# A change to a kernel

A Trainium2 kernel in Tile. Each change is traced through the code before it is run; then its result is given, and at the end why.

## The inputs

From the reference program:

~~~python
D_MODEL = 1024
BATCH = 1
SEQ = 2048
DEPTH = 1
HEAD_DIM = 64
SSM_WIDTH = 3 * D_MODEL // 8
FFT_WIDTH = D_MODEL // 4
ATT_WIDTH = D_MODEL - SSM_WIDTH - FFT_WIDTH
SSM_GROUP = 16
SSM_GROUPS = SSM_WIDTH // SSM_GROUP
SSM_STATE = 64
FFT_HEADS = FFT_WIDTH // HEAD_DIM
N_Q_HEADS = ATT_WIDTH // HEAD_DIM
N_KV_HEADS = 2
GQA_GROUP = N_Q_HEADS // N_KV_HEADS
KV_WIDTH = N_KV_HEADS * HEAD_DIM
IN_WIDTH = SSM_WIDTH + FFT_WIDTH + ATT_WIDTH + 2 * KV_WIDTH
WINDOW = 128
BLOCK = 128
KV_SPAN = 3 * BLOCK
D_FF = ((8 * D_MODEL // 3 + 255) // 256) * 256
DT_MIN = 1e-3
DT_MAX = 1e-1
RMS_EPS = 1e-6
NEG_INF = -1e30
kernel_name = 'hybrid_s5_fnet_swa_convffn_encoder'
_drawn_inputs = setup_inputs
def setup_inputs(seed: int = 0) -> dict:
    key = jax.random.key(seed)
    ks = iter(jax.random.split(key, 32))
    nrm = lambda shape, scale: scale * jax.random.normal(next(ks), shape, jnp.float32)
    L, D, G, P = DEPTH, D_MODEL, SSM_GROUPS, SSM_STATE
    lam_im_base = jnp.pi * jnp.arange(P, dtype=jnp.float32)
    return {
        'x': nrm((BATCH, SEQ, D), 1.0),
        'c': nrm((BATCH, D), 1.0),
        'w_ada': nrm((L, D, 6 * D), 0.5 * D ** -0.5),
        'b_ada': nrm((L, 6 * D), 0.01),
        'g_pre_mix': 1.0 + nrm((L, D), 0.05),
        'g_post_mix': 1.0 + nrm((L, D), 0.05),
        'g_pre_ffn': 1.0 + nrm((L, D), 0.05),
        'g_post_ffn': 1.0 + nrm((L, D), 0.05),
        'w_in': nrm((L, D, IN_WIDTH), D ** -0.5),
        'lam_re': -0.5 + nrm((L, 2, G, P), 0.01),
        'lam_im': lam_im_base + nrm((L, 2, G, P), 0.01),
        'log_dt': jax.random.uniform(next(ks), (L, 2, G), jnp.float32,
                                     minval=math.log(DT_MIN), maxval=math.log(DT_MAX)),
        'b_re': nrm((L, 2, G, P, SSM_GROUP), (2 * SSM_GROUP) ** -0.5),
        'b_im': nrm((L, 2, G, P, SSM_GROUP), (2 * SSM_GROUP) ** -0.5),
        'c_re': nrm((L, G, SSM_GROUP, P), (2 * P) ** -0.5),
        'c_im': nrm((L, G, SSM_GROUP, P), (2 * P) ** -0.5),
        'd_skip': nrm((L, SSM_WIDTH), 1.0),
        'w_glu': nrm((L, SSM_WIDTH, SSM_WIDTH), SSM_WIDTH ** -0.5),
        'w_fft': nrm((L, FFT_HEADS, HEAD_DIM, HEAD_DIM), HEAD_DIM ** -0.5),
        'sink': nrm((L, N_Q_HEADS), 1.0),
        'w_out': nrm((L, D, D), D ** -0.5),
        'w_up': nrm((L, D, 2 * D_FF), D ** -0.5),
        'conv_w': nrm((L, 3, 2 * D_FF), 3 ** -0.5),
        'conv_b': nrm((L, 2 * D_FF), 0.01),
        'w_down': nrm((L, D_FF, D), D_FF ** -0.5),
    }
def setup_inputs(seed=0):
    import zlib
    import numpy as np
    out = dict(_drawn_inputs(seed))
    spreads = {}
    factors = {'b_ada': 3.643,
     'g_post_ffn': 2.819,
     'lam_re': 64.0,
     'log_dt': 24.76,
     'b_re': 22.984,
     'b_im': 23.968,
     'conv_b': 8.0,
     'lam_im': 8.0,
     'c_re': 8.0,
     'c_im': 8.0}
    for name, (base, spread) in spreads.items():
        noise = np.random.default_rng([zlib.crc32(name.encode()), seed]).standard_normal(out[name].shape)
        drawn = base * np.exp(spread * noise) if base else spread * noise
        out[name] = __import__('jax').numpy.asarray(drawn.astype(out[name].dtype))
    for name, factor in factors.items():
        out[name] = (out[name] * factor).astype(out[name].dtype)
    return out
~~~

## The kernel

This version passes the check below. Parts that the changes do not touch are left out, as marked.

~~~python
import math
from contextlib import ExitStack
import numpy as np
import concourse.bass as bass
import concourse.tile as tile
from concourse import mybir
F32 = mybir.dt.float32
F16 = mybir.dt.float16
I32 = mybir.dt.int32
AF = mybir.ActivationFunctionType
ALU = mybir.AluOpType
X = mybir.AxisListType.X
P = 128
T = 2048
KD = 8
NFF = 22
UB = 1028
SW = 256.0
SA = 16.0
ISC = 1.0 / (SW * SA)
DELTA = 8e-6
# ... lines 22 to 25 left out
TP1 = 6.28125
TP2 = 1.9340515136718750e-3
TP3 = float(2 * math.pi - 6.28125 - 1.9340515136718750e-3)
PI_SAFE = 3.1415925
SIN_C = [(-1.0) ** k / math.factorial(2 * k + 1) for k in range(6, 0, -1)]
# ... lines 31 to 39 stand in the diff
    def set(self, t, val=None):
        self.t, self.val, self.done = t, val, True
class Sem:
    def __init__(self, n):
        self.free = [0.0] * n
    def give(self, t, n=1):
        self.free += [t] * n
        self.free.sort()
class Sched:
    def __init__(self):
        self.clk = {}
        self.procs = []
        self.fresh = []
# ... lines 53 to 59 stand in the diff
            try:
                r = p[2].send(val)
            except StopIteration:
                return False
            p[3] = r
            if r[0] == "w":
                if r[1].done:
                    val = r[1].t
                    continue
            elif r[0] == "acq":
                sem, n = r[1], r[2]
                if len(sem.free) >= n + (r[3] if len(r) > 3 else 0):
                    got, sem.free = sem.free[:n], sem.free[n:]
                    val = got[-1]
                    continue
            return True
    def run(self):
        while True:
            moved = True
            while moved:
# ... lines 80 to 86 left out
                for p in list(self.procs):
                    r = p[3]
                    if r[0] == "w" and r[1].done:
                        val = r[1].t
                    elif r[0] == "acq" and len(r[1].free) >= r[2] + (r[3] if len(r) > 3 else 0):
                        n = r[2]
                        val = r[1].free[n - 1]
# ... lines 94 to 102 left out
            for p in self.procs:
                r = p[3]
                if r[0] in ("w", "acq"):
                    continue
                st = max(self.clk.get(r[0], 0.0), r[2])
                if best is None or st < best[0] - 1e-9:
                    best = (st, p)
            assert best is not None, ("emission is stuck", [(p[1], p[2].__qualname__, p[3]) for p in self.procs])
# ... lines 111 to 116 stand in the diff
    n = 1
    for d in ap.shape[1:]:
        n *= d
    return n
class Builder:
# ... lines 122 to 125 left out
    NORM_SLACK = 2.0
# ... lines 127 to 130 left out
    def __init__(self, tc, ctx, A, O):
        self.tc, self.nc, self.A, self.O = tc, tc.nc, A, O
        nc = self.nc
        self.V, self.S, self.G, self.PE, self.SP = nc.vector, nc.scalar, nc.gpsimd, nc.tensor, nc.sync
        self.n = 0
        self.cpool = ctx.enter_context(tc.tile_pool(name="cst", bufs=1))
        self.pool = ctx.enter_context(tc.tile_pool(name="main", bufs=1))
# ... lines 138 to 143 stand in the diff
        return f"{s}_{self.n}"
    def u(self, shape, dt=F32):
        full = UB * 4 // (2 if dt == F16 else 4)
        cnt = int(np.prod(shape))
        assert cnt <= full, (shape, dt)
        t = self.pool.tile([P, full], dt, tag="u", name=self.nm("u"), bufs=self.UNITS)
        return self.shape(t[:, :cnt], shape)
# ... lines 151 to 158 left out
    def const(self, shape, dt=F32, name="c"):
        return self.cpool.tile(list(shape), dt, name=self.nm(name))
    def dt(self, shape, dt):
        return self.dram.tile(list(shape), dt, name=self.nm("d"))
    def dma(self, t, out, in_, rows=None):
        nbytes = out.shape[0] * cols(out) * (2 if out.dtype == F16 else 4)
        t = yield ("Q", max(0.5, nbytes / 340e3), t)
        self.SP.dma_start(out, in_)
        return t + 2.0
    def act(self, t, out, in_, func, **kw):
        t = yield ("A", 0.2 + 0.00084 * cols(out), t)
        self.S.activation(out, in_, func, **kw)
        return t + self.LAT
    def tt(self, t, out, a, b, op, eng="V"):
        t = yield (eng, 0.07 + (0.00105 if eng == "V" else 0.0022) * cols(out), t)
        (self.V if eng == "V" else self.G).tensor_tensor(out, a, b, op)
        return t + self.LAT
    def ts(self, t, out, a, s1, s2, op0, op1=None, eng="V"):
        t = yield (eng, 0.12 + (0.0008 if eng == "V" else 0.001) * cols(out), t)
        e = self.V if eng == "V" else self.G
        if op1 is None:
            e.tensor_scalar(out, a, s1, s2, op0)
        else:
            e.tensor_scalar(out, a, s1, s2, op0, op1)
        return t + self.LAT
    def stt(self, t, out, a, s, b, op0, op1):
        t = yield ("V", 0.13 + 0.00105 * cols(out), t)
        self.V.scalar_tensor_tensor(out, a, s, b, op0, op1)
        return t + self.LAT
# ... lines 188 to 199 left out
    def mm(self, t, ops):
        c = 0.0
        for o, a, b, _, _ in ops:
            n = cols(o)
            c += max(0.426, 0.001676 * n) if a.dtype == F32 else max(0.056, 0.000422 * n)
        t = yield ("PE", c, t)
        for o, a, b, st, sp in ops:
            self.PE.matmul(o, a, b, start=st, stop=sp)
        return t + self.LAT if sp else t
    def mm3(self, t, out, w, rhs, first=True, last=True):
        (wh, wl), (rh, rl) = w, rhs
        return self.mm(t, [(out, wh, rh, first, False), (out, wl, rh, False, False), (out, wh, rl, False, last)])
    def wstream(self, items, q, lead, raw):
        for (src, n), f in zip(items, q):
            t = yield ("acq", lead, 1)
            tr = yield ("acq", raw, 1)
            wf = self.u([n, P])
            w = self.u([2, n, P], F16)
            t = yield from self.dma(max(t, tr), wf, src.rearrange("p (k m) -> p k m", k=n))
            t = yield from self.act(t, w[:, HI], wf, AF.Copy, scale=SW)
            t = yield from self.stt(t, w[:, LO], wf, SW, w[:, HI], ALU.mult, ALU.subtract)
            raw.give(t)
            f.set(t, w)
    def weights(self, items, lead, raw=2, prio=0):
        q = [Fut() for _ in items]
# ... lines 225 to 234 stand in the diff
        self.bank["m"].give(t)
        t = yield from self.stt(t, r, s, 1.5, r, ALU.add, ALU.mult)
        return t
    def mod_scale(self, slots):
        A = self.A
        self.a1 = self.const([P, 8])
        g16, b1 = self.const([P, 8]), self.const([P, 8])
        one, row = self.const([1, 1]), self.const([1, 512])
# ... lines 243 to 245 left out
        t0 = yield from self.ts(t, b1, self.bada[:, 8:16], 1.0, None, ALU.add)
        for h in range(2):
            o = slice(4 * h, 4 * h + 4)
            ws = []
            for q in range(4):
                ta = yield ("acq", slots, 1)
                w = self.u([2, 512])
                ta = yield from self.dma(ta, w, A["w_ada0"][h, q].rearrange("p (a b) -> p a b", a=2))
# ... lines 254 to 269 left out
    def mod_shift(self, slots):
        A = self.A
        self.s1, mod = self.const([P, 8]), self.const([P, 8])
# ... lines 273 to 275 left out
        for k in range(8):
# ... lines 277 to 287 left out
            ta = yield ("w", self.f_a1[k // 4])
            self.f_as[k].set(max(t, ta))
    def setup(self):
        A = self.A
        self.ones, self.ccol = self.const([P, P]), self.const([P, 8])
        self.bada, self.gains = self.const([P, 48]), self.const([P, 4, 8])
        yield from self.mset(0, self.ones, 1.0 / 1024)
        t = yield from self.dma(0, self.ccol, A["c_col"])
        t = yield from self.dma(0, self.bada, A["b_ada"])
        t = yield from self.dma(0, self.gains, A["gains"])
        self.f_cst.set(t)
        self.par, self.sgn = self.const([P, 3, 48]), self.const([P, 1])
        t = yield from self.dma(0, self.par, A["s5par"])
        t = yield from self.dma(0, self.sgn, A["sgn"])
        self.f_par.set(t)
# ... lines 303 to 309 stand in the diff
            t = yield ("V", 1.2, t)
            V.tensor_tensor_reduce(out=w, in0=w, in1=self.crep, op0=ALU.mult, op1=ALU.add, scale=1.0, scalar=0.0,
# ... lines 312 to 318 stand in the diff
        t = yield from self.tt(t1, self.a2, self.a2, self.gains[:, 2], ALU.mult)
        self.f_modr.set(t)
    def affine_split(self, t, x, r, a, b, hi, lo):
        t = yield from self.stt(t, x, x, a, r, ALU.mult, ALU.mult)
        t = yield from self.act(t, hi, x, AF.Identity, bias=b)
        t = yield from self.stt(t, lo, x, b, hi, ALU.add, ALU.subtract)
        return t
    def affine_split2(self, t, x, r, a, b, hi, lo):
        t = yield from self.tt(t, x, x, r, ALU.mult, eng="G")
        t = yield from self.act(t, hi, x, AF.Identity, scale=a, bias=b)
# ... lines 329 to 331 left out
    def norm_x(self, c, slots):
        t0 = yield ("acq", slots, 1)
# ... lines 334 to 336 left out
        for q in range(4):
            x = self.u([2, 512])
            tx.append((yield from self.dma(t0, x, self.A["x"][:, 2 * q:2 * q + 2, c * 512:(c + 1) * 512])))
            xs.append(x)
        sq, ts_ = [], []
        for q in range(4):
            sq.append(self.u([2, 512]))
            t = yield from self.act(tx[q], sq[q], xs[q], AF.Square)
            if q % 2:
                ts_.append((yield from self.tt(t, sq[q - 1], sq[q - 1], sq[q], ALU.add, eng="G" if c and q == 1 else "V")))
        acc = sq[0]
# ... lines 348 to 354 stand in the diff
                ta = yield ("w", self.f_as[k])
                ta = yield from (self.affine_split2 if k % 2 else self.affine_split)(
                    max(tr, ta), xs[q][:, k % 2], rt[:, 0], self.a1[:, k:k + 1], self.s1[:, k:k + 1],
# ... lines 358 to 372 stand in the diff
                                AF.Copy, scale=ISC)
        self.bank["s"].give(t)
        if c % 2 == 1:
            k0 = (c // 2) * 128
            for g in range(8):
                t1 = yield from self.dma(t, self.ud[:, m * 8 + g, k0:k0 + 128].rearrange("(t c) k -> c t k", c=16),
                                         us[16 * g:16 * g + 16])
            if c == 3:
                done.set(t1)
    def ustream(self):
        wq, lead = self.weights([(self.A["w_in"][m], 8) for m in range(3)], 3, 1)
        self.ud = self.dt([P, 24, 256], F32)
        self.f_ud = [Fut() for _ in range(3)]
# ... lines 386 to 389 left out
        for c in range(4):
            if c % 2 == 0:
                us = [self.u([8, P]) for _ in range(3)]
            if c == 0:
                tb = yield ("acq", self.bank["s"], 3)
                pss = [self.ps("s") for _ in range(3)]
                for k in range(8):
                    th = yield ("w", self.f_h[k][0])
# ... lines 398 to 406 left out
    def zstream(self):
        A = self.A
# ... lines 409 to 411 left out
        wq = dict(zip(order[:7], wall))
# ... lines 413 to 416 left out
        for i in range(0, 16, 4):
# ... lines 418 to 420 left out
            for j in range(4):
                o = ps[:, j * P:(j + 1) * P]
                tk = slice(j * P, (j + 1) * P)
                for k in range(8):
                    th = yield ("w", self.f_h[k][i // 4])
# ... lines 426 to 432 left out
        st, fs = [self.u([T], F16) for _ in range(2)], [Fut() for _ in range(4)]
        for c in range(4):
            ps, t = yield from self.ztile(wq[5].val, wq[5].t, c)
            sl = slice(c * 512, (c + 1) * 512)
# ... lines 437 to 439 left out
        for m in range(3):
            t = yield from self.q_tile(m, wq[6 + m], 0)
            lead.give(t)
        for m in (3, 4):
            yield ("w", wq[m])
            w = wq[m].val
            st = [self.u([1024]) for _ in range(2)]
            fs = [Fut() for _ in range(4)]
            for c in range(4):
                ps, t = yield from self.ztile(w, wq[m].t, c)
                self.sc.spawn(self.f_evac(t, ps, st[c // 2][:, (c % 2) * 512:(c % 2) * 512 + 512], fs[c]))
            lead.give(t)
# ... lines 452 to 467 stand in the diff
    def hl_evac(self, t, ps, hi, lo, sc, done, tag="z"):
        t = yield from self.act(t, hi, ps, AF.Copy, scale=sc)
        t = yield from self.stt(t, lo, ps, sc, hi, ALU.mult, ALU.subtract)
        self.bank[tag].give(t)
        done.set(t)
    def store2(self, fs, src, dst, done):
        for f in fs:
            yield ("w", f)
        t = max(f.t for f in fs)
        for s, d in zip(src, dst):
            t1 = yield from self.dma(t, d, s)
# ... lines 479 to 512 left out
    def s5_consts(self):
        A = self.A
        M, ADD, SUB = ALU.mult, ALU.add, ALU.subtract
# ... lines 516 to 525 left out
        par = self.par
        are, aim, ldt = (par[:, i] for i in range(3))
        rr, mag, rs, rc, x0, x1, x2 = (sm[:, i] for i in range(7))
        dt, nr, qr, qi, inv, t0, t1 = (sn[:, i] for i in range(7))
        tw = sn[:, 7:11]
        PR, PI = self.pw[:, 0], self.pw[:, 1]
# ... lines 532 to 558 left out
        for i, tc_, ts_, eng in ((1, t1c, t1s, "V"), (2, t2c, t2s, "G")):
# ... lines 560 to 586 left out
        for dst, src in ((braw, A["b"][0]), (bswp, A["b"][1]), (cc[:, 0], A["cc"][0]), (cc[:, 1], A["cc"][1]),
                         (self.ident, A["ident"]), (self.perm, A["perm"]), (self.id16, A["ident"][0:16, 0:16]),
                         (self.dsk, A["d_skip"])):
# ... lines 590 to 607 left out
        for ts_ in (t1s, t2s):
# ... lines 609 to 612 left out
        self.yd = self.dt([P, 24, 256], F32)
        self.f_s5c.set(t)
    def phasors(self, t, tc_, ts_, i, rc, rs, mag, tw8, eng, done):
        M = ALU.mult
# ... lines 617 to 627 left out
    def s5_prep(self, slots):
        V, S, PE = self.V, self.S, self.PE
        t0 = yield ("w", self.f_s5c)
        for b in range(12):
# ... lines 632 to 634 left out
            PR, PI = self.pw[:, 0], self.pw[:, 1]
# ... lines 636 to 705 left out
    def s5_chain(self):
# ... lines 707 to 711 left out
        M, ADD, SUB = ALU.mult, ALU.add, ALU.subtract
        while True:
# ... lines 714 to 721 left out
            XA, XB = self.ps("s"), self.ps("s")
# ... lines 723 to 783 left out
        fe, fo, d = self.u([2, 1028], F16), self.u([2, 1028], F16), self.u([1025])
        t1 = yield from self.tt(t, d[:, 1:1024], lo_[:, 1:1024], rev, ALU.subtract)
        yield from self.mset(t, d[:, 0:1], 0.0)
        t = yield from self.tt(t1, lo_[:, 1:1024], lo_[:, 1:1024], rev, ALU.add)
        for src, dst, tt_ in ((d[:, :1024], fo, t1), (lo_, fe, t)):
# ... lines 789 to 793 left out
    def fft_w(self):
        A = self.A
        wf = self.const([P, 2, 64])
# ... lines 797 to 825 left out
    def fft_chan(self, m, ab, fab, done):
# ... lines 827 to 829 left out
        t0 = max(self.f_cw.t, self.f_fold[m].t)
        fe, fo = self.f_fold[m].val
        for i, f in ((0, fe), (1, fo)):
            dst = self.u([2, 8, P], F16)
            ab.append(dst)
            w = self.cw[i]
            for par in range(2):
# ... lines 837 to 839 left out
                for j in range(4):
                    tk = slice(par + 256 * j, par + 256 * j + 255, 2)
                    t = yield from self.mm3(t, ps[:, j * P:(j + 1) * P], (f[:, HI, tk], f[:, LO, tk]),
                                            (w[:, HI, m], w[:, LO, m]))
                sl = slice(4 * par, 4 * par + 4)
                self.sc.spawn(self.hl_evac(t, ps.rearrange("p (a b) -> p a b", a=4), dst[:, HI, sl],
                                           dst[:, LO, sl], 1.0 / SW, fab[2 * i + par]), 2)
        tb = yield ("acq", self.bank["z"], 1)
# ... lines 848 to 854 left out
        done.set(t, a10)
    def fft(self):
        NS = 16.0 / (SW * SA * 8.0 * math.sqrt(2048.0))
        q, lead = [Fut() for _ in range(4)], Sem(2)
        self.sc.spawn(self.dft_stream(q, lead), 3)
        ab = [[] for _ in range(2)]
        fab = [[Fut() for _ in range(4)] for _ in range(2)]
        fa = [Fut() for _ in range(2)]
        for m in range(2):
            self.sc.spawn(self.fft_chan(m, ab[m], fab[m], fa[m]), 2)
# ... lines 865 to 871 stand in the diff
            for par in range(2):
                j = 2 * i + par
                td = yield ("w", q[j])
                tb = q[j].val
                for m in range(2):
                    yield ("w", fab[m][j])
                    tz = yield ("acq", self.bank["z"], 1)
                    ps = self.ps("z")
                    t = max(td, tz, fab[m][j].t, t0)
                    a10, a10x = fa[m].val, j == 0
                    for k in range(4):
                        s = 4 * par + k
                        t = yield from self.mm3(t, ps, (ab[m][i][:, HI, s], ab[m][i][:, LO, s]),
# ... lines 885 to 891 stand in the diff
                    ps = self.ps("m")
                    for m in range(2):
                        ops = [(ps[:, m:m + 1], ab[m][i][:, x, 4 * par + k], self.spc[:, k, i:i + 1], k == 0 and x == 0,
                                i == 1 and k == 3 and x == 1) for k in range(4) for x in range(2)]
                        if i == 0:
                            ops += [(ps[:, m:m + 1], fa[m].val[:, x], self.alt[:, 0:1], False, x == 1) for x in range(2)]
                        ts_ = yield from self.mm(max(t, tb), ops)
# ... lines 899 to 914 stand in the diff
        ADD, SUB = ALU.add, ALU.subtract
        for o, p, q, op in ((y[0][:, 0:512], a, c, SUB), (y[1][:, 1023:512:-1], a[:, 1:512], c[:, 1:512], ADD),
                            (y[0][:, 1023:512:-1], b[:, 1:512], d[:, 1:512], ADD), (y[1][:, 0:512], b, d, SUB),
                            (y[0][:, 512:513], sp[:, 0:1], sp[:, 1:2], SUB),
                            (y[1][:, 512:513], sp[:, 0:1], sp[:, 1:2], ADD)):
            t1 = yield from self.tt(t, o, p, q, op)
        yo = [self.u([T], F16) for _ in range(2)]
        for q in range(2):
            sl = slice(q * 1024, q * 1024 + 1024)
            t = yield from self.cast(t1, yo[HI][:, sl], y[q])
            t = yield from self.tt(t, yo[LO][:, sl], y[q], yo[HI][:, sl], SUB)
        for x in range(2):
            t1 = yield from self.dma(t, self.ycd[:, 3 + m, x], yo[x])
        self.f_yfft[m].set(t1)
    def glu(self):
# ... lines 930 to 972 stand in the diff
        self.bank["z"].give(t)
        src = ys[i // 2][:, 2 * (i % 2):2 * (i % 2) + 2].rearrange("p a b -> p (a b)")
        t = yield from self.stt(t, sg, src, SA, sg, ALU.mult, ALU.mult)
        v = sg.rearrange("p (t k) -> p k t", t=2)
        oh, ol = (yo[x].rearrange("p (k t) -> p k t", t=8)[:, :, 2 * i:2 * i + 2] for x in range(2))
        t = yield from self.cast(t, oh, v)
        t = yield from self.tt(t, ol, v, oh, ALU.subtract)
        done.set(t)
    def att_setup(self):
        deps = self.f_qc[0] + [self.f_k, self.f_vd]
        for f in deps + [self.f_yd[G_ATT]]:
            yield ("w", f)
        A = self.A
# ... lines 986 to 994 left out
    def att(self, worker):
        V, PE, SP = self.V, self.PE, self.SP
        for hb in range(8):
# ... lines 998 to 1007 left out
            if worker == 0:
                ta = yield ("w", self.f_att)
                if hb >= 2:
                    ta = yield ("w", self.f_ya[2 * hb - 4])
# ... lines 1012 to 1113 left out
            t = yield from self.stt(t, ya[LO][:, :, ql:ql + 128], pv, 1.0 / SW, ya[HI][:, :, ql:ql + 128],
                                    ALU.mult, ALU.subtract)
            self.bank[bt].give(t)
            self.f_ya[n].set(t)
    def presplit(self):
        self.wod = self.dt([8, P, 2048], F16)
        wq, lead = self.weights([(self.A["w_out"][m], 8) for m in range(8)], 1, 1)
        for m in range(8):
            t = yield ("w", wq[m])
            t = yield from self.dma(t, self.wod[m], wq[m].val.rearrange("p a b c -> p (a b c)"))
            lead.give(t)
# ... lines 1125 to 1131 stand in the diff
            t = yield from self.dma(max(t, self.f_wod.t), w.rearrange("p a b c -> p (a b c)"), self.wod[q.index(f) % 8])
            f.set(t, w)
    def proj(self):
        self.x1d = self.dt([P, 8, T], F32)
        self.h2d = self.dt([2, P, 8, 1536], F16)
        q = [Fut() for _ in range(32)]
        lead = Sem(3)
        self.sc.spawn(self.wo_stream(q, lead))
# ... lines 1140 to 1161 stand in the diff
            for m in range(8):
                tw = yield ("w", q[8 * c + m])
# ... lines 1164 to 1179 stand in the diff
        t = yield from self.act(max(t, tp), acc[:, min(m, 1)], ps, AF.Square, scale=ISC)
        self.bank["z"].give(t)
        if m == 0:
            t = yield from self.ts(t, acc[:, 0], acc[:, 0], DELTA, None, ALU.add)
        else:
            t = yield from self.tt(t, acc[:, 0], acc[:, 0], acc[:, 1], ALU.add)
        fs[m].set(max(t, t1))
    def post(self, c, fs, ys, acc, tail):
        A = self.A
        sl = slice(c * 512, (c + 1) * 512)
        yield ("w", self.f_modr)
        xs, tx = [], []
        def load(q):
            x = self.u([2, 512])
            tx.append((yield from self.dma(0, x, A["x"][:, 2 * q:2 * q + 2, sl])))
            xs.append(x)
        for q in range(2):
# ... lines 1197 to 1227 stand in the diff
                for j in range(2):
                    t1 = yield from self.dma(t1, self.h2d[x][:, 4 * j:4 * j + 4, (c - 1) * 512:c * 512], h2[x][j])
        self.f_h2[c].set(t1, h2)
    PIECES = ((0, 1), (1, 1), (2, 2))
    def ffn(self):
        A = self.A
        self.cwt, self.carry = self.const([P, 44, 4]), self.const([P, 44, 2])
        yield from self.dma(0, self.cwt, A["cw"])
        yield ("w", self.f_z)
        items = []
        for _ in self.PIECES:
            items += [(A["w_up"][i, s], 8) for i in range(NFF) for s in range(2)]
            items += [(A["w_down"][m][:, 1024 * j:1024 * j + n * P], n) for m in range(8) for j, n in ((0, 8), (1, 8), (2, 6))]
        wq, lead = self.weights(items, 6, 2)
# ... lines 1242 to 1253 stand in the diff
                    self.sc.spawn(self.h2_load(self.PIECES[p + 1][0] + j, go, f), 0)
            gs = [Fut() for _ in range(NFF)]
            pairs = Sem(4 - nc_)
            for i in range(NFF):
                yield ("acq", pairs, 1)
                if nc_ == 2:
                    g = self.u([2, UB], F16)
                else:
                    if i % 2 == 0:
                        g2 = self.u([2, 2, 512], F16)
                    g = g2[:, i % 2]
                bk = []
                for s in range(2):
                    f = next(wq)
                    tw = yield ("w", f)
                    w = f.val
                    for q in range(nc_):
# ... lines 1271 to 1280 stand in the diff
                self.sc.spawn(self.ffn_act(c0, nc_, i, bk, g, gs[i], pairs))
            yield from self.ffn_down(c0, nc_, gs, wq, lead, go)
    def h2_load(self, c, go, f):
        t0 = yield ("w", go)
        tw = yield ("w", self.f_h2[c])
        h2 = [[self.u([4, 512], F16) for _ in range(2)] for _ in range(2)]
        for x in range(2):
            for j in range(2):
                t = yield from self.dma(max(t0, tw), h2[x][j], self.h2d[x][:, 4 * j:4 * j + 4, (c - 1) * 512:c * 512])
# ... lines 1290 to 1294 left out
    def piece(c0, nc_):
        t0 = max(512 * c0 - 1, 0)
        t1 = 512 * (c0 + nc_) - 1
        return t0, (T if t1 == T - 1 else t1) - t0
    def ffn_act(self, c0, nc_, i, bk, g, done, pairs):
# ... lines 1300 to 1303 left out
        for s in range(2):
            ch = 2 * i + s
# ... lines 1306 to 1338 left out
    def ffn_down(self, c0, nc_, gs, wq, lead, go):
        NT = self.piece(c0, nc_)[1]
        chunks = [(0, NT)] if nc_ == 1 else self.LAST
        ssq = self.u([UB])
        ys, fs, fx = [], [[Fut() for _ in chunks] for _ in range(8)], [Fut() for _ in range(8)]
        for m in range(8):
# ... lines 1345 to 1373 left out
            if m == 6:
                self.sc.spawn(self.x1_load(c0, nc_, t, fx), 3)
                rr = self.u([UB])
# ... lines 1377 to 1379 left out
        ps = ps[:, :cols(y[:, o])]
# ... lines 1381 to 1389 left out
    def x1_load(self, c0, nc_, t0, fx):
        p0, NT = self.piece(c0, nc_)
        for m in range(8):
# ... lines 1393 to 1397 left out
                x1 = x2[:, m % 2]
            t = yield from self.dma(t0, x1[:, :NT], self.x1d[:, m, p0:p0 + NT])
            fx[m].set(t, x1)
    def ffn_out(self, c0, nc_, ch, f, fx, ys, ssq, rr):
# ... lines 1402 to 1408 stand in the diff
            t = yield from self.stt(tr, y, y, self.gf[:, m:m + 1], rr[:, o], ALU.mult, ALU.mult)
            t = yield from self.tt(max(t, tx), y, y, x1, ALU.add, eng="VG"[m % 2])
            yield from self.dma(t, self.O["out"][m * P:(m + 1) * P, p0 + ch[0]:p0 + ch[0] + ch[1]], y)
    def build(self):
# ... lines 1413 to 1419 stand in the diff
        self.f_k = Fut()
        self.f_vd, self.f_z, self.f_s5c, self.f_s5q, self.f_cw, self.f_att, self.f_modr, self.f_wod, self.f_pj = F(9)
        self.f_yd, self.f_q, self.f_ya, self.f_h2 = F(12), F(8), F(16), F(4)
        self.s5q, self.s5end, self.yatt = [], False, {}
        sp = self.sc.spawn
        sp(self.setup())
        xslots = Sem(3)
        sp(self.norm_x(0, xslots))
        adas = Sem(12)
        sp(self.mod_scale(adas))
        sp(self.mod_shift(adas))
# ... lines 1431 to 1437 stand in the diff
        sp(self.zstream(), 2)
        sp(self.mod_rest(), 4)
        sp(self.late(), 3)
        self.sc.run()
    def late(self):
        sp = self.sc.spawn
        yield ("w", self.f_ud[2])
        sp(self.presplit(), 4)
        sp(self.fft_w(), 4)
# ... lines 1447 to 1449 left out
        self.ycd = self.dt([P, 5, 2, T], F16)
# ... lines 1451 to 1471 left out
    for par in range(2):
        tt = 2 * (128 * np.arange(4)[None, :] + t[:, None]) + par
# ... lines 1474 to 1523 left out
def _program(arrs):
    import concourse.bacc as bacc
    nc = bacc.Bacc("TRN2", target_bir_lowering=False, num_devices=1)
    A = {k: nc.dram_tensor(k, v.shape, mybir.dt.from_np(v.dtype), kind="ExternalInput").ap() for k, v in arrs.items()}
# ... lines 1528 to 1541 left out
~~~

## The check

Each version is built for the chip and then run in the instruction-level simulator with its race detector on. The run must end, and the outputs must be finite and agree with the reference within bounds. A version can fail by a data race, a semaphore race, a deadlock, NaN or inf, wrong values, a read of memory that it has not written, or a refusal by the build. The simulator fills memory that was never written with NaN and refuses most reads of bytes that still belong to an earlier tile. Tile gives a tile its slot at its first write; tiles of one tag take their slots in the order in which the code first writes them, while other ready work may be reordered; a deadlock over slots is found when the kernel is built. The race detector takes semaphore waits and drains, with what follows from them, as order. Queue order serves between TensorE's matmuls and transposes, except in the row-tile case below; on another engine it does not order a compute instruction's write after an earlier compute instruction's read, whatever the distance. It also counts as data races, when nothing orders them, two engines on one PSUM bank and 32-partition quadrant, reads included; two matmuls from different row tiles of one tiling mode into one bank and quadrant; and two Pool instructions in which different Q7 cores both read or both write the same 16 partitions, the cores being counted from each operand's start partition. A wait on an engine's compute instruction covers its earlier compute instructions. Most reads of SBUF or PSUM bytes last written under another tensor's name are refused, padding included.

## Change 1, to the kernel above

~~~diff
--- before.py
+++ after.py
@@ -31,9 +31,13 @@
 COS_C = [(-1.0) ** k / math.factorial(2 * k) for k in range(7, 0, -1)]
 EXP_C = [1.0 / 5040, 1.0 / 720, 1.0 / 120, 1.0 / 24, 1.0 / 6, 0.5, 1.0]
 HI, LO = 0, 1
-G_CHAN = 4
-G_ATT = 10
-G_GLU = 8
+G_CHAN = 3
+G_ATT = 7
+G_GLU = 10
+G_MOD = 12
+G_ZR = 8
+PK = 100
+BIAS = {}
 class Fut:
     def __init__(self):
         self.t, self.val, self.done = 0.0, None, False
@@ -53,7 +57,7 @@
         self.seq = 0
     def spawn(self, gen, prio=0):
         self.seq += 1
-        p = [prio, self.seq, gen, None, True]
+        p = [prio, self.seq, gen, None, BIAS.get(gen.__name__, 0.0)]
         self.fresh.append(p)
     def _advance(self, p, val):
         while True:
@@ -111,6 +115,7 @@
             st, p = best
             r = p[3]
             self.clk[r[0]] = st + r[1]
+            self.tc.cur_priority = 1000000 + int(PK * (st - p[4]))
             if not self._advance(p, st + r[1]):
                 self.procs.remove(p)
 def cols(ap):
@@ -138,6 +143,7 @@
         self.psum = ctx.enter_context(tc.tile_pool(name="ps", bufs=1, space=bass.MemoryType.PSUM))
         self.dram = ctx.enter_context(tc.tile_pool(name="dr", bufs=1, space=bass.MemoryType.DRAM))
         self.sc = Sched()
+        self.sc.tc = tc
         self.bank = {k: Sem(n) for k, n in self.PTAGS.items()}
     def nm(self, s):
         self.n += 1
@@ -225,10 +231,12 @@
         ls = Sem(lead)
         self.sc.spawn(self.wstream(items, q, ls, Sem(raw)), prio)
         return q, ls
-    def rnorm(self, t, ssq, cn, r, s, slack=0.0):
+    def rnorm(self, ssqs, cn, r, s, slack=0.0):
         tb = yield ("acq", self.bank["m"], 1)
         p = self.ps("m")[:, :cn]
-        t = yield from self.mm(max(t + slack, tb), [(p, self.ones, ssq, True, True)])
+        for i, (t, a) in enumerate(ssqs):
+            tb = yield from self.mm(max(t + slack, tb), [(p, self.ones, a, i == 0, i == len(ssqs) - 1)])
+        t = tb
         t = yield from self.act(t, r, p, AF.Abs_reciprocal_sqrt)
         t = yield from self.act(t, s, r, AF.Square)
         t = yield from self.stt(t, s, p, -0.5, s, ALU.mult, ALU.mult)
@@ -303,7 +311,7 @@
     def mod_rest(self):
         A, V = self.A, self.V
         mod = self.const([P, 32])
-        yield ("w", self.f_as[7])
+        yield ("w", self.f_yd[G_MOD] if G_MOD < 12 else self.f_as[7])
         for j in range(32):
             w = self.u([1024])
             t = yield from self.dma(0, w, A["w_ada"][8 + j])
@@ -312,7 +320,8 @@
                                    accum_out=mod[:, j:j + 1])
         self.gm, self.a2, self.s2, self.gf = (self.const([P, 8]) for _ in range(4))
         t = yield from self.tt(t, mod, mod, self.bada[:, 16:48], ALU.add)
-        yield from self.tt(t, self.gm, mod[:, 0:8], self.gains[:, 1], ALU.mult)
+        t1 = yield from self.tt(t, self.gm, mod[:, 0:8], self.gains[:, 1], ALU.mult)
+        yield from self.ts(t1, self.gm, self.gm, ISC, None, ALU.mult)
         yield from self.tt(t, self.gf, mod[:, 24:32], self.gains[:, 3], ALU.mult)
         yield from self.ts(t, self.s2, mod[:, 8:16], SA, None, ALU.mult)
         t1 = yield from self.ts(t, self.a2, mod[:, 16:24], 1.0, SA, ALU.add, ALU.mult)
@@ -348,7 +357,7 @@
         t = yield from self.tt(max(ts_), acc, acc, sq[2], ALU.add)
         t = yield from self.stt(t, acc[:, 0], acc[:, 0], DELTA, acc[:, 1], ALU.add, ALU.add)
         rt = self.u([2, 512])
-        tr = yield from self.rnorm(t, acc[:, 0], 512, rt[:, 0], rt[:, 1])
+        tr = yield from self.rnorm([(t, acc[:, 0])], 512, rt[:, 0], rt[:, 1])
         h = self.h[c] = [[self.u([4, 512], F16) for _ in range(2)] for _ in range(2)]
         for q in range(4):
             for k in (2 * q, 2 * q + 1):
@@ -358,15 +367,22 @@
                     h[HI][k // 4][:, k % 4], h[LO][k // 4][:, k % 4])
                 self.f_h[k][c].set(ta)
         slots.give(ta)
+        if c:
+            yield ("w", self.f_ud[2])
+            for x in range(2):
+                for j in range(2):
+                    ta = yield from self.dma(ta, self.hd[x][:, 4 * j:4 * j + 4, (c - 1) * 512:c * 512], h[x][j])
+            self.f_hd[c].set(ta)
     def hk(self, k, c, sl=slice(None)):
         return tuple(self.h[c][x][k // 4][:, k % 4, sl] for x in range(2))
-    def ztile(self, w, tw, c, spare=0, tag="z"):
+    def ztile(self, w, tw, c, spare=0, tag="z", fh=None):
         t = yield ("acq", self.bank[tag], 1, spare)
         ps = self.ps(tag)
         t = max(t, tw)
         for k in range(8):
-            th = yield ("w", self.f_h[k][c])
-            t = yield from self.mm3(max(t, th), ps, (w[:, HI, k], w[:, LO, k]), self.hk(k, c), k == 0, k == 7)
+            th = fh.t if fh else (yield ("w", self.f_h[k][c]))
+            r = tuple(fh.val[x][k // 4][:, k % 4] for x in range(2)) if fh else self.hk(k, c)
+            t = yield from self.mm3(max(t, th), ps, (w[:, HI, k], w[:, LO, k]), r, k == 0, k == 7)
         return ps, t
     def u_evac(self, t, us, ps, m, c, done):
         t = yield from self.act(t, us[:, :, (c % 2) * 64:(c % 2) * 64 + 64], ps.rearrange("p (k t) -> p t k", t=8),
@@ -452,16 +468,31 @@
             self.sc.spawn(self.fold(fs, st, self.f_fold[m - 3]))
         self.sc.spawn(self.zrest(wall[7:], lead), 3)
     def zrest(self, wq, lead):
+        yield ("w", self.f_yd[G_ZR])
+        fs, room = [Fut() for _ in range(4)], Sem(1)
+        self.sc.spawn(self.h_load(fs, room), 3)
         for c in range(1, 4):
+            yield ("w", fs[c])
             for m in range(3):
-                t = yield from self.q_tile(m, wq[m], c)
+                t = yield from self.q_tile(m, wq[m], c, fs[c])
+                if m == 1:
+                    room.give(t)
                 if c == 3:
                     lead.give(t)
         self.f_z.set(t)
-    def q_tile(self, m, wf, c):
+    def h_load(self, fs, room):
+        for c in range(1, 4):
+            t0 = yield ("acq", room, 1)
+            t1 = yield ("w", self.f_hd[c])
+            h = [[self.u([4, 512], F16) for _ in range(2)] for _ in range(2)]
+            for x in range(2):
+                for j in range(2):
+                    t = yield from self.dma(max(t0, t1), h[x][j], self.hd[x][:, 4 * j:4 * j + 4, (c - 1) * 512:c * 512])
+            fs[c].set(t, h)
+    def q_tile(self, m, wf, c, fh=None):
         yield ("w", wf)
         st, f = self.u([2, 512], F16), Fut()
-        ps, t = yield from self.ztile(wf.val, wf.t, c, 2 if c else 0)
+        ps, t = yield from self.ztile(wf.val, wf.t, c, 2 if c else 0, fh=fh)
         self.sc.spawn(self.hl_evac(t, ps, st[:, HI], st[:, LO], SA * ISC / 8, f), 2)
         self.sc.spawn(self.store2([f], [st], [self.qd[m, :, :, c * 512:(c + 1) * 512]], self.f_qc[c][m]), 2)
         return t
@@ -865,7 +896,8 @@
         t0 = 0.0
         for m in range(2):
             t0 = max(t0, (yield ("w", fa[m])))
-        ev, te, sp = [[] for _ in range(2)], [0.0] * 2, self.const([P, 2, 2], name="spec")
+        ev, sp = [[] for _ in range(2)], self.const([P, 2, 2], name="spec")
+        fe = [[[Fut() for _ in range(2)] for _ in range(2)] for _ in range(2)]
         for i in range(2):
             for m in range(2):
                 ev[m].append(self.u([2, 512]))
@@ -885,7 +917,7 @@
                                                 (tb[HI][:, k], tb[LO][:, k]), k == 0, k == 3 and not a10x)
                     if a10x:
                         t = yield from self.mm(t, [(ps, a10[:, x], self.alt, False, x == 1) for x in range(2)])
-                    self.sc.spawn(self.dft_evac(t, ps, ev[m][i], par, NS, te, m), 2)
+                    self.sc.spawn(self.dft_evac(t, ps, ev[m][i], par, NS, fe[m][i]), 2)
                 lead.give(t)
                 if par == i:
                     tb = yield ("acq", self.bank["m"], 1)
@@ -899,16 +931,19 @@
                     ts_ = yield from self.act(ts_, sp[:, i], ps[:, 0:2], AF.Copy, scale=NS)
                     self.bank["m"].give(ts_)
         for m in range(2):
-            self.sc.spawn(self.fft_out(max(ts_, te[m]), m, ev[m], sp[:, :, m]), 2)
-    def dft_evac(self, t, ps, e, par, NS, te, m):
+            self.sc.spawn(self.fft_out(ts_, fe[m][0] + fe[m][1], m, ev[m], sp[:, :, m]), 2)
+    def dft_evac(self, t, ps, e, par, NS, fe):
         if par == 0:
             t = yield from self.act(t, e[:, 0], ps, AF.Copy, scale=NS)
         else:
-            t = yield from self.stt(max(t, te[m]), e[:, 1], ps, -NS, e[:, 0], ALU.mult, ALU.add)
+            te = yield ("w", fe[0])
+            t = yield from self.stt(max(t, te), e[:, 1], ps, -NS, e[:, 0], ALU.mult, ALU.add)
             t = yield from self.stt(t, e[:, 0], ps, NS, e[:, 0], ALU.mult, ALU.add)
-        te[m] = t
         self.bank["z"].give(t)
-    def fft_out(self, t, m, ev, sp):
+        fe[par].set(t)
+    def fft_out(self, t, fe, m, ev, sp):
+        for f in fe:
+            t = max(t, (yield ("w", f)))
         a, b = ev[0][:, 0], ev[0][:, 1]
         c, d = ev[1][:, 0], ev[1][:, 1]
         y = [self.u([1024]) for _ in range(2)]
@@ -930,43 +965,43 @@
         A = self.A
         yield ("w", self.f_yd[G_GLU])
         wq, lead = self.weights([(A["w_glu"][m], 3) for m in range(3)], 2, 1)
-        ys, yh, ty = [], [], []
+        ys, yh, fy = [], [], []
         for m in range(3):
-            for f in self.f_yd[4 * m:4 * m + 4]:
-                yield ("w", f)
-            tf = max(f.t for f in self.f_yd[4 * m:4 * m + 4])
-            yy = [self.u([4, 256]) for _ in range(2)]
-            hl = [self.u([8, 256], F16) for _ in range(2)]
+            yield ("w", self.f_yd[4 * m + 1])
+            ys.append([self.u([4, 256]) for _ in range(2)])
+            yh.append([self.u([8, 256], F16) for _ in range(2)])
+            fy.append([Fut() for _ in range(2)])
             for q in range(2):
-                for g in range(8):
-                    t = yield from self.dma(tf, yy[q][16 * g:16 * g + 16],
-                                            self.yd[64 * q:64 * q + 64, m * 8 + g].rearrange("(t c) k -> c t k", c=16))
-                t = yield from self.act(t, yy[q], yy[q], AF.Gelu_apprx_tanh)
-                sl = slice(4 * q, 4 * q + 4)
-                t = yield from self.act(t, hl[HI][:, sl], yy[q], AF.Copy, scale=SA)
-                t = yield from self.stt(t, hl[LO][:, sl], yy[q], SA, hl[HI][:, sl], ALU.mult, ALU.subtract)
-            ys.append(yy)
-            yh.append(hl)
-            ty.append(t)
-        t0 = max(ty)
+                self.sc.spawn(self.glu_in(m, q, ys[m][q], yh[m], fy[m][q]), 1)
         for m in range(3):
-            t = yield ("w", wq[m])
+            tw = yield ("w", wq[m])
             w = wq[m].val
-            t0 = max(t, t0)
             yo = [self.u([T], F16) for _ in range(2)]
             fs = [Fut() for _ in range(4)]
             for i in range(4):
                 tb = yield ("acq", self.bank["z"], 1)
                 ps = self.ps("z")
                 sl = slice(2 * i, 2 * i + 2)
-                t = max(t0, tb)
+                t = max(tw, tb)
                 for k in range(3):
-                    t = yield from self.mm3(t, ps, (w[:, HI, k], w[:, LO, k]),
+                    ty = yield ("w", fy[k][i // 2])
+                    t = yield from self.mm3(max(t, ty), ps, (w[:, HI, k], w[:, LO, k]),
                                             tuple(yh[k][x][:, sl].rearrange("p a b -> p (a b)") for x in range(2)),
                                             k == 0, k == 2)
                 self.sc.spawn(self.glu_out(t, ps, i, ys[m], yo, fs[i]))
             lead.give(t)
             self.sc.spawn(self.store2(fs, yo, [self.ycd[:, m, x] for x in range(2)], self.f_yssm[m]))
+    def glu_in(self, m, q, y, hl, done):
+        for b in range(4):
+            tf = yield ("w", self.f_yd[4 * m + b])
+            for g in (2 * b, 2 * b + 1):
+                t = yield from self.dma(tf, y[16 * g:16 * g + 16],
+                                        self.yd[64 * q:64 * q + 64, m * 8 + g].rearrange("(t c) k -> c t k", c=16))
+        t = yield from self.act(t, y, y, AF.Gelu_apprx_tanh)
+        sl = slice(4 * q, 4 * q + 4)
+        t = yield from self.act(t, hl[HI][:, sl], y, AF.Copy, scale=SA)
+        t = yield from self.stt(t, hl[LO][:, sl], y, SA, hl[HI][:, sl], ALU.mult, ALU.subtract)
+        done.set(t)
     def glu_out(self, t, ps, i, ys, yo, done):
         sg = self.u([512])
         t = yield from self.act(t, sg, ps, AF.Sigmoid, scale=ISC)
@@ -1125,7 +1160,7 @@
         self.f_wod.set(t)
     def wo_stream(self, q, lead):
         yield ("w", self.f_wod)
-        yield ("w", self.f_yssm[2])
+        yield ("w", self.f_yd[11])
         for f in q:
             t = yield ("acq", lead, 1)
             w = self.u([2, 8, P], F16)
@@ -1140,22 +1175,14 @@
         tail = Sem(1)
         for c in range(4):
             sl = slice(c * 512, (c + 1) * 512)
-            deps = self.f_yssm + self.f_yfft + self.f_ya[4 * c:4 * c + 4]
-            for f in deps:
-                yield ("w", f)
-            t0 = max(f.t for f in deps)
             tl = yield ("acq", tail, 1)
-            t0 = max(t0, tl)
+            yield ("w", self.f_modr)
+            for f in self.f_ya[4 * c:4 * c + 4]:
+                ta = yield ("w", f)
             yc = [self.u([2, 2, 512], F16) for _ in range(3)]
-            for j in range(3):
-                n = min(2, 5 - 2 * j)
-                for i in range(n):
-                    t1 = yield from self.dma(t0, yc[j][:, i], self.ycd[:, 2 * j + i, :, sl])
-            t0 = t1
-            def rhs(k):
-                if k < 5:
-                    return yc[k // 2][:, k % 2, HI], yc[k // 2][:, k % 2, LO]
-                return self.yatt[c][HI][:, k - 5], self.yatt[c][LO][:, k - 5]
+            fk = [Fut() for _ in range(5)]
+            for k, f in enumerate(self.f_yssm + self.f_yfft):
+                self.sc.spawn(self.yc_load(k, tl, f, yc[k // 2][:, k % 2], sl, fk[k]), 1)
             ys = [self.u([2, 512]) for _ in range(4)]
             acc = self.u([2, 512])
             fs = [Fut() for _ in range(8)]
@@ -1164,16 +1191,26 @@
                 w = q[8 * c + m].val
                 tb = yield ("acq", self.bank["z"], 1)
                 ps = self.ps("z")
-                t = max(t0, tb, tw)
-                for k in range(8):
-                    t = yield from self.mm3(t, ps, (w[:, HI, k], w[:, LO, k]), rhs(k), k == 0, k == 7)
+                t = max(tb, tw, tl, self.f_modr.t)
+                for i, k in enumerate((5, 6, 7, 3, 4, 0, 1, 2)):
+                    if k < 5:
+                        tk = yield ("w", fk[k])
+                        r = yc[k // 2][:, k % 2, HI], yc[k // 2][:, k % 2, LO]
+                    else:
+                        tk = ta
+                        r = self.yatt[c][HI][:, k - 5], self.yatt[c][LO][:, k - 5]
+                    t = yield from self.mm3(max(t, tk), ps, (w[:, HI, k], w[:, LO, k]), r, i == 0, i == 7)
                 lead.give(t)
                 if 8 * c + m == self.ATT1:
                     self.f_pj.set(t)
                 self.sc.spawn(self.proj_evac(t, ps, ys[m // 2][:, m % 2], acc, m, fs))
             self.sc.spawn(self.post(c, fs, ys, acc, tail))
+    def yc_load(self, k, t, f, dst, sl, done):
+        t1 = yield ("w", f)
+        t = yield from self.dma(max(t, t1), dst, self.ycd[:, k, :, sl])
+        done.set(t)
     def proj_evac(self, t, ps, y, acc, m, fs):
-        t1 = yield from self.act(t, y, ps, AF.Copy, scale=ISC)
+        t1 = yield from self.act(t, y, ps, AF.Copy, scale=self.gm[:, m:m + 1])
         tp = 0.0
         if m:
             tp = yield ("w", fs[m - 1])
@@ -1197,31 +1234,37 @@
             yield from load(q)
         t = yield ("w", fs[7])
         t = max(f.t for f in fs)
+        slack = self.NORM_SLACK if c else 0.0
         rt = self.u([2, 512])
-        tr = yield from self.rnorm(max(t, self.f_modr.t), acc[:, 0], 512, rt[:, 0], rt[:, 1], self.NORM_SLACK if c else 0.0)
-        acc = self.u([2, 512])
+        tr = yield from self.rnorm([(max(t, self.f_modr.t), acc[:, 0])], 512, rt[:, 0], rt[:, 1], slack)
+        rb = rt[:, 0:1].to_broadcast([P, 2, 512])
+        sqs = []
         for q in range(4):
             y, x = ys[q], xs[q]
-            for i in range(2):
-                t = yield from self.stt(tr, y[:, i], y[:, i], self.gm[:, 2 * q + i:2 * q + i + 1], rt[:, 0],
-                                        ALU.mult, ALU.mult)
+            t = yield from self.tt(tr, y, y, rb, ALU.mult)
             t = yield from self.tt(max(t, tx[q]), y, y, x, ALU.add, eng="VGVG"[q])
             yield from self.dma(t, self.x1d[:, 2 * q:2 * q + 2, sl], y)
-            t = yield from self.act(t, acc if q == 0 else x, y, AF.Square)
-            if q:
+            t = yield from self.act(t, x, y, AF.Square)
+            if q == 0:
+                t = yield from self.ts(t, x[:, 0], x[:, 0], DELTA, None, ALU.add)
+                acc = x
+            elif c:
                 t = yield from self.tt(t, acc, acc, x, ALU.add)
+            sqs += [(t, x[:, 0]), (t, x[:, 1])]
             if q < 2:
                 yield from load(q + 2)
-        t = yield from self.stt(t, acc[:, 0], acc[:, 0], DELTA, acc[:, 1], ALU.add, ALU.add)
+        if c:
+            t = yield from self.tt(t, acc[:, 0], acc[:, 0], acc[:, 1], ALU.add)
+            sqs = [(t, acc[:, 0])]
         rt = self.u([2, 512])
-        tr = yield from self.rnorm(t, acc[:, 0], 512, rt[:, 0], rt[:, 1], self.NORM_SLACK if c else 0.0)
+        tr = yield from self.rnorm(sqs, 512, rt[:, 0], rt[:, 1], slack)
         h2 = [[self.u([4, 512], F16) for _ in range(2)] for _ in range(2)]
-        for q in range(4):
-            y = ys[q]
-            for i in range(2):
-                k = 2 * q + i
-                t1 = yield from self.affine_split(tr, y[:, i], rt[:, 0], self.a2[:, k:k + 1], self.s2[:, k:k + 1],
-                                                  h2[HI][k // 4][:, k % 4], h2[LO][k // 4][:, k % 4])
+        for k in range(8):
+            t1 = yield from (self.affine_split2 if k % 2 else self.affine_split)(
+                tr, ys[k // 2][:, k % 2], rt[:, 0], self.a2[:, k:k + 1], self.s2[:, k:k + 1],
+                h2[HI][k // 4][:, k % 4], h2[LO][k // 4][:, k % 4])
+            if c == 0:
+                self.f_h2k[k].set(t1, h2)
         tail.give(t1)
         if c:
             for x in range(2):
@@ -1242,12 +1285,8 @@
         wq = iter(wq)
         self.bi = 0
         f_in = [[Fut() for _ in range(nc_)] for _, nc_ in self.PIECES]
-        f_in[0] = [self.f_h2[0]]
         for p, (c0, nc_) in enumerate(self.PIECES):
-            h2 = []
-            for f in f_in[p]:
-                th = yield ("w", f)
-                h2.append(f.val)
+            fk = [[f] * 8 for f in f_in[p]] if p else [self.f_h2k]
             go = Fut()
             if p + 1 < len(self.PIECES):
                 for j, f in enumerate(f_in[p + 1]):
@@ -1271,10 +1310,12 @@
                         tag = self.next_bank(nc_)
                         tb = yield ("acq", self.bank[tag], 1)
                         ps = self.ps(tag)
-                        t = max(tb, tw, th)
+                        t = max(tb, tw)
                         for k in range(8):
-                            t = yield from self.mm3(t, ps, (w[:, HI, k], w[:, LO, k]),
-                                                    (h2[q][HI][k // 4][:, k % 4], h2[q][LO][k // 4][:, k % 4]),
+                            th = yield ("w", fk[q][k])
+                            h2 = fk[q][k].val
+                            t = yield from self.mm3(max(t, th), ps, (w[:, HI, k], w[:, LO, k]),
+                                                    (h2[HI][k // 4][:, k % 4], h2[LO][k // 4][:, k % 4]),
                                                     k == 0, k == 7)
                         bk.append((t, tag, ps))
                     lead.give(t)
@@ -1402,7 +1443,7 @@
         p0, NT = self.piece(c0, nc_)
         t = yield ("w", f)
         o = slice(ch[0], ch[0] + ch[1])
-        tr = yield from self.rnorm(t, ssq[:, o], ch[1], rr[:, o], ssq[:, o], self.NORM_SLACK)
+        tr = yield from self.rnorm([(t, ssq[:, o])], ch[1], rr[:, o], ssq[:, o], self.NORM_SLACK)
         for m in range(8):
             tx = yield ("w", fx[m])
             y, x1 = ys[m][:, o], fx[m].val[:, o]
@@ -1413,7 +1454,8 @@
         F = lambda n: [Fut() for _ in range(n)]
         self.f_par = Fut()
         self.f_cst, self.f_as, self.f_ml, self.f_a1 = Fut(), F(8), F(2), F(2)
-        self.h = {}
+        self.h, self.hd = {}, self.dt([2, P, 8, 1536], F16)
+        self.f_hd, self.f_h2k = F(4), F(8)
         self.f_h = [F(4) for _ in range(8)]
         self.f_v, self.f_fold, self.f_yfft, self.f_yssm = F(4), F(2), F(2), F(3)
         self.f_qc = [F(3) for _ in range(4)]
@@ -1431,7 +1473,7 @@
         for c in range(1, 4):
             sp(self.norm_x(c, xslots))
         sp(self.s5_consts(), 1)
-        sp(self.s5_prep(Sem(3)), 1)
+        sp(self.s5_prep(Sem(4)), 1)
         for _ in range(3):
             sp(self.s5_chain(), 1)
         sp(self.ustream(), 1)
~~~

### Trace

1. The diff in order.
- Constants: G_CHAN, G_ATT and G_GLU change; G_MOD, G_ZR, PK and BIAS are new.
- `spawn`: `p[4]` goes from True to a bias. `run` sets `tc.cur_priority`.
- `rnorm`: takes a list of (t, tile) and accumulates them in one "m" bank.
- `mod_rest`: `gm` is scaled by ISC; the gate is selectable.
- `norm_x`: `h[1..3]` is spilled to DRAM `hd`. `ztile`, `q_tile`, `zrest` and `h_load` read it back into "u" tiles.
- `fft`, `dft_evac`, `fft_out`: the `te` times become Futs.
- `glu`: loading moves to `glu_in`, and matmuls wait per k and half.
- `wo_stream`: the gate is `f_yd[11]`. `proj`: `yc_load` per k, new k order, scale `gm`.
- `post`: broadcast multiply, squares in `x`, per-k `f_h2k`.
- `ffn`: waits per k. `ffn_out`: list argument. `build`: `hd`, `f_hd`, `f_h2k`, `s5_prep(Sem(4))`.

2. Scheduler. With BIAS empty, `p[4]` is 0.0, so the priority is 1000000 + int(100·st). Can priorities move backwards? Yes: a process woken with an old t on a quiet engine gets a smaller st than the one just emitted. That reorders ready work only. Data dependencies come from Tile's access history, and tiles of one tag are first written in code order. A use of `p[4]` in the left-out scheduler lines is not visible.

3. `rnorm`. One entry gives start True, stop True, as before. Eight entries (`post`, c=0): i=0 starts, i=1..6 neither, i=7 stops. All eight target one `p` of 512 fp32, one 2 KiB bank; the Trainium skill's PSUM page says the first matmul clears the bits and later ones accumulate. No second group uses that tile in between. The bank is returned after the last read, the stt on `p`.

4. Spill of h. `hd` is [2, P, 8, 1536]; c=1 writes columns 0:512, c=3 writes 1024:1536, each tile [P,4,512]. `h_load` reads the same slices. Is every byte written before its read? `t1 = yield ("w", self.f_hd[c])` emits the load after the four stores, and DRAM pool tiles carry tracked dependencies, so completion is awaited. `self.f_ud` is created by `ustream`, and `norm_x` reaches it only after its awaited modulation work, as `late` already reads it. The room semaphore: one free at c=1; given at m=1 of c=1, so c=2 loads while m=2 reads the old tiles. c=3 likewise; the last give is unused. The `zrest` gate `f_yd[8]` is a valid index of 12.

5. Modulation and scales. `gm` is multiplied by ISC in place on V, emitted before `f_modr.set`. `proj` now waits `f_modr` before tiles reach `proj_evac`, so `gm` has a writer under its name. y = ps·ISC·gm, then y·rt in `post`; previously ps·ISC, then ·gm·rt. Equal. The sum of squares still uses `scale=ISC` on ps without gm, as the norm needs. A [P,1] scale operand on an ACTIVATE from PSUM is legal per the ScalarE page of the Trainium skill.

6. `post`. `rb` is [P,1,512] broadcast to [P,2,512], a zero step in the free dimension, read by V; the partition dimension is untouched. The residual add reads x before `act(t, x, y, Square)` overwrites it, and Tile orders that. c=0: DELTA goes once into x[:,0] of q=0; 128·8e-6/1024 = 1e-6, RMS_EPS. c≥1: acc = xs[0], q=1..3 added, halves summed, one matmul. Both agree with the old total. `affine_split2` on odd k uses G on SBUF operands only for the printed lines; its tail is left out.

7. FFT. Could `e[:,1]` be formed before `e[:,0]`? par=1 waits `fe[0]`, set after the par=0 ACTIVATE is emitted. `fft_out` waits four Futs, so it is emitted after both evacuations. This is tighter than the float list, which did not hold emission.

8. `glu`. For m=2: b=0..3 waits f_yd[8..11], groups 16..23, two per block: 12·2 = 24, which matches `yd`. y slices 16g cover all 128 partitions for g=0..7 before Gelu. `hl` halves 0:4 and 4:8 come from q=0 and q=1; slice i=0,1 needs `fy[k][0]`, i=2,3 needs `fy[k][1]`, given by `i // 2`. No byte is read early.

9. Held banks. `proj` keeps one "z" bank while it awaits `fk[0..2]`, hence `f_yssm`, hence `glu`, which itself needs "z". `fft` also needs "z". Is this a cycle? `proj` holds one bank at a time, since m=1 follows m=0; `glu` holds one awaiting `fy`, which awaits s5 blocks, not `proj`. `zrest` wants one with two spare and may wait, yet neither `glu` nor the FFT chain needs `zrest`. With several "z" banks it unwinds. `ffn` now holds one bank of `next_bank` while awaiting `f_h2k[0]`, which needs `rnorm`'s "m" bank. `next_bank` and PTAGS are left out, so a conflict is not shown.

10. `proj` order. k runs 5,6,7,3,4,0,1,2; i=0 starts, i=7 stops, all eight present. `yc[k//2][:, k%2]` matches `ycd[:, k, :, sl]`: [P,2,512] both. The unused half of `yc[2]` is never read. `ta` is the last of four attention Futs, yet all four are waited for.

11. `ffn`. p=0: `fk = [f_h2k]`, q=0, eight Futs each with val h2, set at c=0 only, after that k's split. p=1,2: `[f]*8`, filled by `h2_load`, spawned in the previous piece. `f_in[0]` is no longer waited on by anything.

12. "u" slots. Spilling shortens h[1..3]; three or so early wo weights and a fourth prep slot lengthen others. UNITS and the prep body are left out, so no count can be formed; printed lines show no tile live across its own wait.

13. Forecast. No race or wrong index follows; the algebra agrees. The riskiest new access is the `hd` reload, closed by `yield ("w", self.f_hd[c])`. What remains is a slot or bank deadlock through unseen counts. A pass is the likelier result.

Verdict before the run: it passes the check (chance of passing: 70 in 100).

### Result

The version passed the check.

## Why change 1 passed

A near version read memory that it had not written, or went out of bounds:

~~~text
RuntimeError: Attempt to read data for sbuf tensor u_597_4106 (id: 389) accessed memory that's potentially conflicting with
  - u_636_4345 (line 155, 
~~~

From that version to this one:

~~~diff
--- before.py
+++ after.py
@@ -897,5 +897,6 @@
         for m in range(2):
             t0 = max(t0, (yield ("w", fa[m])))
-        ev, te, sp = [[] for _ in range(2)], [0.0] * 2, self.const([P, 2, 2], name="spec")
+        ev, sp = [[] for _ in range(2)], self.const([P, 2, 2], name="spec")
+        fe = [[[Fut() for _ in range(2)] for _ in range(2)] for _ in range(2)]
         for i in range(2):
             for m in range(2):
@@ -917,5 +918,5 @@
                     if a10x:
                         t = yield from self.mm(t, [(ps, a10[:, x], self.alt, False, x == 1) for x in range(2)])
-                    self.sc.spawn(self.dft_evac(t, ps, ev[m][i], par, NS, te, m), 2)
+                    self.sc.spawn(self.dft_evac(t, ps, ev[m][i], par, NS, fe[m][i]), 2)
                 lead.give(t)
                 if par == i:
@@ -931,14 +932,17 @@
                     self.bank["m"].give(ts_)
         for m in range(2):
-            self.sc.spawn(self.fft_out(max(ts_, te[m]), m, ev[m], sp[:, :, m]), 2)
-    def dft_evac(self, t, ps, e, par, NS, te, m):
+            self.sc.spawn(self.fft_out(ts_, fe[m][0] + fe[m][1], m, ev[m], sp[:, :, m]), 2)
+    def dft_evac(self, t, ps, e, par, NS, fe):
         if par == 0:
             t = yield from self.act(t, e[:, 0], ps, AF.Copy, scale=NS)
         else:
-            t = yield from self.stt(max(t, te[m]), e[:, 1], ps, -NS, e[:, 0], ALU.mult, ALU.add)
+            te = yield ("w", fe[0])
+            t = yield from self.stt(max(t, te), e[:, 1], ps, -NS, e[:, 0], ALU.mult, ALU.add)
             t = yield from self.stt(t, e[:, 0], ps, NS, e[:, 0], ALU.mult, ALU.add)
-        te[m] = t
         self.bank["z"].give(t)
-    def fft_out(self, t, m, ev, sp):
+        fe[par].set(t)
+    def fft_out(self, t, fe, m, ev, sp):
+        for f in fe:
+            t = max(t, (yield ("w", f)))
         a, b = ev[0][:, 0], ev[0][:, 1]
         c, d = ev[1][:, 0], ev[1][:, 1]
~~~

The version holds because emission of the FFT evacuations is now ordered by Futs. The stt with `par == 1` reads `e[:, 0]`, which the ACTIVATE with `par == 0` writes. Tile derives dependencies from the order in which the code writes the instructions, so the ACTIVATE must be emitted first. `te = yield ("w", fe[0])` holds the stt back until then, because `fe[par].set(t)` runs after the write. `fft_out` likewise waits for all four Futs before reading `ev`.

The near version passed only times: `max(t, te[m])` reads a float and `max(ts_, te[m])` is evaluated at spawn. Neither stops a process from emitting before its producer. A consumer emitted early reads the half of a "u" tile that has not been written, where the bytes of the slot still belong to the tile that held it before. The message fits: data read as `u_597_4106` conflicts with `u_636_4345`, which is named later but can be first written earlier, since `ev` tiles are created before the waits that precede their first write. It does not say which instruction read, so whether the reader was the stt or `fft_out` is not shown; the only lines that differ are these.

The unaltered kernel had the same floats and passed; there its emission times happened to put producers first. The rule comes from the code and the check's description of slots, not a skill page.

On a chip. No chip run of this version is shown, and a pass in the simulator leaves that open.

The trace in hindsight. Step 7 decided it: `fe[0]` is "set after the par=0 ACTIVATE is emitted", and the float list "did not hold emission". Step 13 nevertheless named the `hd` reload as the riskiest access.

Step 5 says "`proj` now waits `f_modr` before tiles reach `proj_evac`", which is right. Step 12 says "three or so early wo weights"; `lead = Sem(3)` gives three. Step 11's "`f_in[0]` is no longer waited on by anything" is true of the printed lines.

Step 12 is false where it says that "printed lines show no tile live across its own wait": `glu_in` writes `y` for one block and then waits on `f_yd` for the next, and `norm_x` holds `h[1..3]` across `yield ("w", self.f_ud[2])`. 

Steps 2, 6, 9 and 12 rested partly on left-out lines. The pass settles the slot and bank doubts of steps 9 and 12.

To carry over. Where a generator scheduler decides emission order, check that each consumer waits on a Fut its producer sets after writing, or is otherwise held back until that write is emitted (spawned after it, or later in the same generator), since a shared float time does not hold back emission.
